# A change to a kernel

A Trainium2 kernel in Tile. Each change is traced through the code before it is run; then its result is given, and at the end why.

## The inputs

From the reference program:

~~~python
D_MODEL = 1024
BATCH = 1
SEQ = 512
DEPTH = 2
GRID_W = 64
CTX_LEN = 256
HEAD_DIM = 64
CONV_W = 512
CONV_K = 31
NA_HEADS = 8
NA_W = NA_HEADS * HEAD_DIM
NA_KH_MAX = 8
NA_KW = 16
NA_QCW = 16
NA_KCW = 32
NA_NCB = GRID_W // NA_QCW
GQA_Q_HEADS = 8
GQA_KV_HEADS = 2
GQA_Q_W = GQA_Q_HEADS * HEAD_DIM
GQA_KV_W = GQA_KV_HEADS * HEAD_DIM
Q_BLOCK = 128
N_BRANCH = 3
FFN_HIDDEN = ((8 * D_MODEL + 767) // 768) * 256
ROPE_THETA = 10000.0
EPS = 1e-6
NEG = -1e30
IN_SPLITS = (2 * CONV_W, NA_W, NA_W, NA_W, GQA_Q_W, GQA_KV_W, GQA_KV_W, N_BRANCH * D_MODEL)
IN_WIDTH = sum(IN_SPLITS)
kernel_name = "hybrid_conv_natten_gqa_diffusion_trunk"
_drawn_inputs = setup_inputs
def setup_inputs(seed: int = 0) -> dict:
    key = jax.random.key(seed)
    ks = jax.random.split(key, 23)
    L, D = DEPTH, D_MODEL
    def nrm(k, shape, s):
        return jax.random.normal(k, shape, jnp.float32) * s
    return {
        "x": nrm(ks[0], (BATCH, SEQ, D), 1.0),
        "c": nrm(ks[1], (BATCH, D), 1.0),
        "ctx": nrm(ks[2], (BATCH, CTX_LEN, D), 1.0),
        "c_ctx": nrm(ks[3], (D,), 1.0),
        "w_mod": nrm(ks[4], (L, D, 6 * D), 0.5 * D ** -0.5),
        "b_mod": nrm(ks[5], (L, 6 * D), 0.01),
        "norm1_g": 1.0 + nrm(ks[6], (L, D), 0.05),
        "norm2_g": 1.0 + nrm(ks[7], (L, D), 0.05),
        "w_in": nrm(ks[8], (L, D, IN_WIDTH), D ** -0.5),
        "conv_w": nrm(ks[9], (L, CONV_K, CONV_W), CONV_K ** -0.5),
        "conv_b": nrm(ks[10], (L, CONV_W), 0.01),
        "conv_ln_g": 1.0 + nrm(ks[11], (L, CONV_W), 0.05),
        "conv_ln_b": nrm(ks[12], (L, CONV_W), 0.01),
        "w_conv_out": nrm(ks[13], (L, CONV_W, D), CONV_W ** -0.5),
        "na_rpb": nrm(ks[14], (L, NA_HEADS, 2 * NA_KH_MAX - 1, 2 * NA_KW - 1), 0.1),
        "w_na_out": nrm(ks[15], (L, NA_W, D), NA_W ** -0.5),
        "q_norm_g": 1.0 + nrm(ks[16], (L, HEAD_DIM), 0.05),
        "k_norm_g": 1.0 + nrm(ks[17], (L, HEAD_DIM), 0.05),
        "w_gqa_out": nrm(ks[18], (L, GQA_Q_W, D), GQA_Q_W ** -0.5),
        "w_out": nrm(ks[19], (L, D, D), D ** -0.5),
        "w_ffn_in": nrm(ks[20], (L, D, 2 * FFN_HIDDEN), D ** -0.5),
        "w_ffn_out": nrm(ks[21], (L, FFN_HIDDEN, D), FFN_HIDDEN ** -0.5),
        "final_g": 1.0 + nrm(ks[22], (D,), 0.05),
    }
def setup_inputs(seed=0):
    import zlib
    import numpy as np
    out = dict(_drawn_inputs(seed))
    spreads = {}
    factors = {'b_mod': 4.298,
     'norm1_g': 6.256,
     'conv_b': 8.0,
     'conv_ln_g': 6.424,
     'conv_ln_b': 8.0,
     'na_rpb': 8.0,
     'q_norm_g': 8.0,
     'k_norm_g': 8.0}
    for name, (base, spread) in spreads.items():
        noise = np.random.default_rng([zlib.crc32(name.encode()), seed]).standard_normal(out[name].shape)
        drawn = base * np.exp(spread * noise) if base else spread * noise
        out[name] = __import__('jax').numpy.asarray(drawn.astype(out[name].dtype))
    for name, factor in factors.items():
        out[name] = (out[name] * factor).astype(out[name].dtype)
    return out
~~~

## The kernel

This version passes the check below. Parts that the changes do not touch are left out, as marked.

~~~python
from contextlib import ExitStack
import concourse.bass as bass
import concourse.tile as tile
from concourse import mybir
from concourse._compat import with_exitstack
from concourse.masks import make_identity
F32 = mybir.dt.float32
F32R = mybir.dt.float32r
AF = mybir.ActivationFunctionType
ALU = mybir.AluOpType
AX = mybir.AxisListType
PSUM = bass.MemoryType.PSUM
DRAM = bass.MemoryType.DRAM
PE = mybir.EngineType.PE
SP = mybir.EngineType.SP
P = 128
DEPTH = 2
D = 1024
KT = D // P
SEQ = 512
CTX = 256
TOK = SEQ + CTX
EPS = 1e-6
NEG = -1e30
NPRE = 3
SKEW = 3
NHID = 22
# ... lines 28 to 34 stand in the diff
NVEC = V_FINAL + 8
def f32(ap):
    return ap.bitcast(F32)
@with_exitstack
def trunk(es: ExitStack, tc: tile.TileContext, xin, cvec, vecs, gq, rope, wmod_s, wmod_r, w_in, w_gqa,
          rpb, w_br, w_out, w_fi, w_fo, out):
    nc = tc.nc
    act, dve, pool, pe, dma = nc.scalar, nc.vector, nc.gpsimd, nc.tensor, nc.sync
    cp = es.enter_context(tc.tile_pool(name="const", bufs=1))
    mp = es.enter_context(tc.tile_pool(name="main", bufs=1))
    dp = es.enter_context(tc.tile_pool(name="spill", bufs=1, space=DRAM))
    pp = es.enter_context(tc.tile_pool(name="psum", bufs=1, space=PSUM))
    NU = TUNE["nu"]
    def unit(name, dt=F32):
        return mp.tile([P, TOK], dt, tag="u", bufs=NU, name=name)
    def wide(name, dt=F32):
        return mp.tile([P, 816], dt, tag="U", bufs=6, name=name)
    def small(name, n):
        return mp.tile([P, n], F32, tag="sm%d" % n, bufs=8, name=name)
    PS_BUFS = dict(zip(("mm", "s", "t", "o"), TUNE["ps"]))
    def psum(tag, name):
        return pp.tile([P, 512], F32, tag=tag, bufs=PS_BUFS[tag], name=name)
    turn = [0]
    def psum_any(name):
        turn[0] += 1
        return psum(("mm", "s", "mm", "s", "s")[turn[0] % 5], name)
# ... lines 61 to 66 left out
    cT = cp.tile([P, KT, 2], F32, name="cT")
    dma.dma_start(cT, cvec)
    vec = cp.tile([P, NVEC], F32, name="vec")
    dma.dma_start(vec, vecs)
    cs = cp.tile([P, KT, 2], F32, name="cs")
    cth = cp.tile([P, KT, 2], F32, name="cth")
    act.activation(cth, cT, AF.Tanh, scale=0.5)
    dve.tensor_scalar(cth, cth, 0.5, 0.5, ALU.mult, ALU.add)
    dve.tensor_mul(cs, cth, cT)
    cs4 = cp.tile([P, KT, 4], F32R, name="cs4")
    dve.tensor_copy(cs4[:, :, 0:2], cs)
    dve.tensor_sub(cs4[:, :, 2:4], cs, f32(cs4[:, :, 0:2]))
    cs0 = cp.tile([P, KT, 4], F32, name="cs0")
# ... lines 80 to 83 left out
    mods = [cp.tile([P, 48, 2], F32, name="mods%d" % l) for l in range(DEPTH)]
    scl1 = [cp.tile([P, KT, 2], F32, name="scl1_%d" % l) for l in range(DEPTH)]
    scl2 = [cp.tile([P, KT, 2], F32, name="scl2_%d" % l) for l in range(DEPTH)]
    hlb = cp.tile([P, DEPTH * 4], F32, name="hlb")
    for l in range(DEPTH):
        dve.tensor_scalar(hlb[:, l * 4:l * 4 + 4], vec[:, l * V_LAYER + V_LB:l * V_LAYER + V_LB + 4],
                          0.5, None, ALU.mult)
    xd = dp.tile([KT, P, TOK], F32, name="xd")
    gd = [dp.tile([24, P, TOK], F32, name="gd%d" % l) for l in range(DEPTH)]
    od = [dp.tile([8, P, TOK], F32, name="od%d" % l) for l in range(DEPTH)]
# ... lines 94 to 97 left out
    def load_w(src, n):
        raw = mp.tile([P, 1024], F32, tag="wraw", bufs=TUNE["rb"], name="wraw")
        dma.dma_start(raw[:, :n], src)
        hi = mp.tile([P, 1024], F32R, tag="whi", bufs=TUNE["wb"], name="whi")
        lo = mp.tile([P, 1024], F32R, tag="wlo", bufs=TUNE["wb"], name="wlo")
        act.copy(hi[:, :n], raw[:, :n])
        last_lo[0] = dve.tensor_sub(lo[:, :n], raw[:, :n], f32(hi[:, :n])).ins
        return hi, lo
    def load_wk(src, k):
        hi, lo = load_w(src, k * P)
        return (hi[:, :k * P].rearrange("p (k f) -> p k f", k=k),
                lo[:, :k * P].rearrange("p (k f) -> p k f", k=k))
    def group_steps(ps, wk, ah, al, c0, c1):
        n = len(ah)
        i = 0
        for k in range(n):
            for w, a in ((wk[0], ah), (wk[0], al), (wk[1], ah)):
                pe.matmul(ps[:, :c1 - c0], w[:, k, :], a[k][:, c0:c1], start=i == 0, stop=i == 3 * n - 1)
                i += 1
            yield 3 * (c1 - c0)
    def drain(steps):
        for _ in steps:
            pass
    def group(*args):
        drain(group_steps(*args))
    def mods_start(sp, blk):
        st = {}
        def load(kk):
            raw = sp.tile([P, 1024], F32, tag="sraw", bufs=6, name="sraw")
            dma.dma_start(raw, wmod_s[blk, kk])
            st[kk] = [(cs0, raw)]
            if kk % 2 == 1:
                hi = sp.tile([P, 1024], F32R, tag="shi", bufs=3, name="shi")
                lo = sp.tile([P, 1024], F32R, tag="slo", bufs=3, name="slo")
                act.copy(hi, raw)
                dve.tensor_sub(lo, raw, f32(hi))
                st[kk] = [(cs4, hi), (cs4, lo)]
        def mul(kk):
            if kk == 0:
                st["ps"] = psum("mm", "mps")
            for i in range(2):
                k = kk * 2 + i
                for j, (c, w) in enumerate(st[kk]):
                    pe.matmul(st["ps"][0:4, :], c[:, k, :], w[:, i * 512:i * 512 + 512],
                              start=k + j == 0, stop=k == KT - 1 and j == 1)
        def fin():
            row = sp.tile([4, 512], F32, tag="srow", bufs=2, name="srow")
            act.copy(row, st["ps"][0:4, :])
            po = psum("t", "mpo")
# ... lines 147 to 157 left out
    def mods_rest(rp, l, blk, nv=2, on_pool=False):
        st = {}
        def piece(k):
            raw = rp.tile([P, 512], F32, tag="mraw", bufs=2, name="mraw")
            dma.dma_start(raw, wmod_r[l, blk, k])
            if k == 0:
                st["a"] = mp.tile([P, 2, 512], F32, tag="macc", bufs=1, name="macc")
            a = st["a"]
            for v in range(nv):
                c = cs[:, k, v:v + 1]
                if on_pool:
                    if k == 0:
                        pool.tensor_scalar(a[:, v, :], raw, c, 1.0, ALU.mult, ALU.mult)
                    else:
                        t = rp.tile([P, 512], F32, tag="mtmp", bufs=1, name="mtmp")
                        pool.tensor_scalar(t, raw, c, 1.0, ALU.mult, ALU.mult)
                        pool.tensor_add(a[:, v, :], a[:, v, :], t)
                elif k == 0:
                    dve.tensor_scalar(a[:, v, :], raw, c, None, ALU.mult)
                else:
                    dve.scalar_tensor_tensor(a[:, v, :], raw, c, a[:, v, :], ALU.mult, ALU.add)
        def fin():
            ps = psum("t", "mps")
            a = st["a"]
# ... lines 182 to 186 left out
            dve.tensor_tensor(mods[l][:, f0:f0 + 4, 0:nv],
                              ps[:, 0:8].rearrange("p (i v) -> p i v", v=2)[:, :, 0:nv],
                              lv(l, V_BM + f0, 4).unsqueeze(2).broadcast_to([P, 4, nv]), ALU.add)
        return [lambda k=k: piece(k) for k in range(KT)] + [None, None, fin]
    def make_scale(dst, l, goff, m0, nv=2):
        for v in range(nv):
            dve.scalar_tensor_tensor(dst[:, :, v], mods[l][:, m0:m0 + 8, v], 1.0, lv(l, goff, 8),
                                     ALU.add, ALU.mult)
    def col_power(acc, offs, scale, name):
        n = len(offs)
        ps = psum("t", "ss")
        for j, o in enumerate(offs):
            pe.matmul(ps[:, j:j + 1], acc[:, o:o + P], ones[:, 0:1], start=True, stop=True)
        return power(ps, n, scale, name)
    def power(ps, n, scale, name):
        v = small(name + "v", 24)
        dve.tensor_scalar(v[:, :n], ps[:, :n], scale, EPS, ALU.mult, ALU.add)
# ... lines 204 to 206 left out
    def bcast_diag(r, n):
        dg = unit("dg")
        dve.tensor_tensor(dg[:, :n * P].rearrange("p (n t) -> p n t", t=P),
                          ident.unsqueeze(1).broadcast_to([P, n, P]),
                          r[:, :n].unsqueeze(2).broadcast_to([P, n, P]), ALU.mult)
        return dg
    def bcast_mm(dg, n, tag, name):
        res = []
        for c0 in range(0, n * P, 512):
            c1 = min(c0 + 512, n * P)
            ps = psum(tag, name)
            pe.matmul(ps[:, :c1 - c0], ones, dg[:, c0:c1], start=True, stop=True)
            res.append((ps, c0, c1))
        return res
    def bcast_cols(r, n, tag, name):
        return bcast_mm(bcast_diag(r, n), n, tag, name)
    def square_acc(xt, acc, f, c0, c1):
        if f == 0:
            act.activation(acc[:, c0:c1], xt[:, c0:c1], AF.Square)
        else:
# ... lines 227 to 261 stand in the diff
          tc.manual_schedule(engines={PE, SP, mybir.EngineType.DVE, mybir.EngineType.Activation,
                                      mybir.EngineType.Pool})):
        acc = unit("acc")
        xts = []
        blks = [mods_start(sp, blk) for blk in (0, 2, 1, 3)]
        def load_x(f):
            xt = unit("x0")
            dma.dma_start(xt, xin[f])
            square_acc(xt, acc, f, 0, TOK)
            xts.append(xt)
        rb = unit("rb")
        st = {}
        def r_part(i):
            if i == 0:
                st["r"] = col_power(acc, [j * P for j in range(TOK // P)], 1.0 / D, "n")
            elif i == 1:
                st["dg"] = bcast_diag(st["r"], TOK // P)
            else:
                for ps, c0, c1 in bcast_mm(st["dg"], TOK // P, "s", "nbc"):
                    act.copy(rb[:, c0:c1], ps[:, :c1 - c0])
        xr = {}
        H = [], []
        def xr_part(k, eng):
            xr[k] = unit("xr")
            eng.tensor_mul(xr[k], xts[k], rb)
        def norm_part(k):
            h, lo = unit("hh", F32R), unit("hl", F32R)
            t = xr[k]
            for c0, c1, v in BOTH:
                sc, sh = scl1[0][:, k, v:v + 1], mods[0][:, k, v:v + 1]
                if v == 0:
                    dve.tensor_scalar(t[:, c0:c1], t[:, c0:c1], sc, sh, ALU.mult, ALU.add)
                else:
                    act.activation(t[:, c0:c1], t[:, c0:c1], AF.Identity, bias=sh, scale=sc)
            act.copy(h, t)
            dve.tensor_sub(lo, t, f32(h))
            H[0].append(h)
            H[1].append(lo)
        kv0 = [psum(q, "gq") for q in ("mm", "s", "s", "mm", "mm", "o")]
        def kv_part(k0):
            for k in range(k0, k0 + 4):
                wh, wl = w2_first[k // 4]
                o = (k % 4) * 256
                for t, ps in enumerate(kv0):
                    for i, (a, w) in enumerate(((H[0][k], wh), (H[0][k], wl), (H[1][k], wh))):
                        pe.matmul(ps[:, :256], a[:, t * P:(t + 1) * P], w[:, o:o + 256],
                                  start=k + i == 0, stop=k == KT - 1 and i == 2)
        order = ("x0 x1 x2 x3 x4 x5 x6 x7 s0 s1 s2 s3 t0 t1 r0 t2 t3 s4 s5 t4 f0 r1 t5 r2 p0 p2 p4 p6 d1 s6 s7 w0 t6 t7 d3 "
                 "s8 s9 t8 f1 d5 s10 s11 t9 t10 t11 s12 s13 n0 d7 s14 s15 t12 f2 n1 t13 t14 t15 n2 f3 n3 g0 n4 n5 n6 n7 g4")
        for q in order.split():
            kind, i = q[0], int(q[1:])
            if kind == "w":
                w2_first = [load_w(w_gqa[0, 2, i], 1024) for i in range(2)]
            elif kind == "x":
                load_x(i)
            elif kind == "r":
                r_part(i)
            elif kind == "n":
                norm_part(i)
            elif kind in "dp":
                xr_part(i, dve if kind == "d" else pool)
            elif kind == "f":
                blks[i][2]()
            elif kind == "g":
                kv_part(i)
            else:
                blks[i // 4]["st".index(kind)](i % 4)
    for l in range(DEPTH):
# ... lines 330 to 336 stand in the diff
                while n > 0 and bg:
                    b = bg.pop(0)
                    if b is None:
                        return
                    b()
                    n -= 1
        def bg_all():
            while bg:
                bg_step(len(bg))
        hh, hl = H
        mrg = {}
        def load_branch(sl):
            yield 0
            h, lo, o = unit("aoh", F32R), unit("aol", F32R), unit("aor")
            dma.dma_start(o[:, :TQ], od[l][sl - 4, :, :TQ])
            act.copy(h[:, :TQ], o[:, :TQ])
            dve.tensor_sub(lo[:, :TQ], o[:, :TQ], f32(h[:, :TQ]))
            mrg["o", sl] = (h, lo)
        def branch(f, b):
            fp, fi = f // 2, f % 2
            if fi == 0 or ("w", fp, b) not in mrg:
                mrg["w", fp, b] = load_wk(w_br[l, b, fp], 8)
            w = mrg["w", fp, b]
            if b == 0:
                mrg["y", f] = unit("ys")
            y = mrg["y", f]
            tg = unit("tg")
            dma.dma_start(tg[:, :TQ], gd[l][b * 8 + f, :, :TQ])
            wk = (w[0][:, fi * 4:fi * 4 + 4, :], w[1][:, fi * 4:fi * 4 + 4, :])
            src = [mrg["o", b * 4 + k] for k in range(4)]
            for c0, c1 in ranges(TQ):
                ps = psum_any("br")
                yield from group_steps(ps, wk, [q[0] for q in src], [q[1] for q in src], c0, c1)
                if b == 0:
                    dve.scalar_tensor_tensor(y[:, c0:c1], tg[:, c0:c1], 1.0, ps[:, :c1 - c0], ALU.add, ALU.mult)
                else:
# ... lines 373 to 378 stand in the diff
            dma.dma_start(rraw, rope)
            rr = rraw.rearrange("p (t z d) -> p t z d", t=6, z=2)
            tabs = []
            for i, sc in ((0, 0.125), (2, 1.0)):
                tb = unit("rtab")
                tv = tb.rearrange("p (t z d) -> p t z d", t=6, z=2)
                for z in range(2):
                    g = gt[:, i + z, :].unsqueeze(1).broadcast_to([P, 6, 64])
                    dve.scalar_tensor_tensor(tv[:, :, z, :], rr[:, :, z, :], sc, g, ALU.mult, ALU.mult)
                tabs.append(tv)
            def rope_norm(raw, tok0, ntok, nh, tab):
                n = ntok * nh
                sq = unit("rsq")
                act.activation(sq[:, :n * 64], raw[:, :n * 64], AF.Square)
                ss = small("rss", 24)
                dve.tensor_reduce(ss[:, :n], sq[:, :n * 64].rearrange("p (n d) -> p n d", d=64), AX.X, ALU.add)
                dve.tensor_scalar(ss[:, :n], ss[:, :n], 1.0 / 64, EPS, ALU.mult, ALU.add)
# ... lines 396 to 398 left out
                dve.tensor_tensor(rv, rv, r[:, :n].unsqueeze(2).broadcast_to([P, n, 64]), ALU.mult)
                r4 = raw.rearrange("p (t h d) -> p t h d", t=ntok, h=nh)
                tb = unit("rtb")
                t4 = tb[:, :n * 64].rearrange("p (t h d) -> p t h d", t=ntok, h=nh)
                nlat = 0
                for t in range(ntok):
                    if tok0 + t >= 4:
                        continue
                    nlat += 1
                    x5 = r4[:, t].rearrange("p h (z s d) -> p h z s d", z=2, s=2)
                    y5 = t4[:, t].rearrange("p h (z s d) -> p h z s d", z=2, s=2)
                    s5 = tab[:, tok0 + t, 1, :].rearrange("p (z s d) -> p z s d", z=2, s=2)
                    for s in range(2):
                        dve.tensor_tensor(
                            y5[:, :, :, s, :], x5[:, :, :, 1 - s, :],
                            s5[:, :, s, :].unsqueeze(1).broadcast_to([P, nh, 2, 16]), ALU.mult)
                for t in range(ntok):
                    cc = tab[:, tok0 + t, 0, :].unsqueeze(1).broadcast_to([P, nh, 64])
                    dve.tensor_tensor(r4[:, t], r4[:, t], cc, ALU.mult)
# ... lines 418 to 436 stand in the diff
                    act.copy(hi[:, c0:c1], ps[:, :n])
                    dve.tensor_sub(lo[:, c0:c1], ps[:, :n], f32(hi[:, c0:c1]))
                else:
                    act.activation(hi[:, c0:c1], ps[:, :n], AF.Copy, scale=scale)
                    dve.scalar_tensor_tensor(lo[:, c0:c1], ps[:, :n], scale, f32(hi[:, c0:c1]),
                                             ALU.mult, ALU.subtract)
            def stack_q(hi, lo, T):
                res = []
                for h in range(2):
                    q = unit("qs", F32R)
                    dma.dma_start(f32(q)[0:64, :T], f32(hi)[h * 64:h * 64 + 64, :T])
                    dma.dma_start(f32(q)[64:128, :T], f32(lo)[h * 64:h * 64 + 64, :T])
                    res.append(q)
                return res
            def stack_k(hi, lo):
                res = []
                for h in range(2):
                    pr = []
                    for src in (hi, lo):
                        k = unit("ks", F32R)
                        dma.dma_start(f32(k)[0:64], f32(src)[h * 64:h * 64 + 64])
                        dma.dma_start(f32(k)[64:128], f32(src)[h * 64:h * 64 + 64])
                        pr.append(k)
                    res.append(pr)
                return res
            def transpose_pair(src, T, tag):
                hi = unit("th", F32R)
                lo = unit("tl", F32R)
                for c0, c1 in ranges(T):
                    ps = psum(tag, "tp")
                    for t in range(c0 // P, c1 // P):
# ... lines 468 to 482 stand in the diff
                dve.tensor_tensor(gv[t // 3][:, t % 3, :, 1, :], vps, f32(gv[t // 3][:, t % 3, :, 0, :]),
                                  ALU.subtract)
            rope_norm(kraw, 0, 6, 2, tabs[1])
            gk = []
            def turn_k():
                gk.extend(stack_k(*transpose_pair(lambda t: kraw[:, t * P:(t + 1) * P], TOK, "s")))
            gq_st = {}
            plan = []
            def next_w():
                while len(plan) > 0 and len(ready) < 2:
                    ready.append(plan.pop(0)())
                return ready.pop(0)
            ready = []
            def gqa_q_chunk(ch):
                steps = []
                def tok(t):
                    if t == 0:
                        gq_st["w"] = load_gqa(ch) if ch == 0 else next_w()
                        gq_st["raw"] = [unit("qraw") for _ in range(2)]
                    ps = psum(FIRST[t % 5] if ch == 0 else "mm", "gq")
                    yield from gqa_steps(ps, gq_st["w"], t)
                    act.copy(gq_st["raw"][t // 3][:, (t % 3) * 256:(t % 3) * 256 + 256], ps[:, :256])
# ... lines 505 to 512 left out
                def turn_pair(pr):
                    yield 0
                    raw = gq_st["raw"]
                    hi, lo = transpose_pair(
                        lambda t: raw[t // 3][:, (t % 3) * 256 + pr * P:(t % 3) * 256 + pr * P + P], TQ,
                        "s" if ch == 0 else "mm")
                    gq_st[ch * 2 + pr] = stack_q(hi, lo, TQ)
                def rope_norm_q1(raw1):
                    rope_norm(raw1[:, 0:256], 3, 1, 4, tabs[0])
                def tok_fin(t):
                    yield from tok(t)
# ... lines 524 to 527 left out
            q0 = gqa_q_chunk(0)
            for step in q0[0]:
                drain(step())
            UW = TQ + 2 * PAD + (0 if last else PAD)
            YW = UW - 2 * PAD
            utiles, ytiles = [], []
            def utile(name):
                return wide(name)[:, :UW]
            def conv_taps(j, t):
                if t == 0:
                    ytiles.append(utile("y"))
                u, y = utiles[j], ytiles[j]
                w = lv(l, V_CW + j * TAPS + t)
                if t == 0:
                    dve.tensor_scalar(y[:, :YW], u[:, 0:YW], w, lv(l, V_CB + j), ALU.mult, ALU.add)
# ... lines 543 to 545 left out
            def glu_gate(j):
                sg = sgs[j] = unit("sg")
                wk = load_wk(w_in[l, 4 + j], KT)
# ... lines 549 to 553 left out
            def glu_value(j):
                sg = sgs[j]
# ... lines 556 to 560 left out
                wk = load_wk(w_in[l, j], KT)
# ... lines 562 to 574 left out
            def ln_bcast(dg, name):
                bc = bcast_mm(dg, len(offs), "mm", "lbc")
# ... lines 577 to 619 left out
                dve.scalar_tensor_tensor(y[:, :YW], y[:, :YW], lv(l, V_LG + j), ln["rb"][:, :YW],
                                         ALU.mult, ALU.mult)
# ... lines 622 to 650 left out
            def na_pair(p):
                st = {}
# ... lines 653 to 694 left out
            def gate(g):
                st = {}
# ... lines 697 to 708 left out
            def unit_s(u, qi):
                K = u["k"]
                for qt in (u["qt"][qi],):
# ... lines 712 to 719 left out
                    if u["kind"] == "na":
                        k0 = 64 * (0, 1, 3, 4)[qt]
# ... lines 722 to 733 left out
                    elif u["kind"] == "gqa":
                        s1 = psum("s", "s")
                        score(s1, 0, SEQ)
                        s2 = psum("s", "s")
# ... lines 738 to 755 left out
            def unit_t(u, qi):
                nk = u["w"] // P
# ... lines 758 to 771 left out
            def unit_v(u):
# ... lines 773 to 778 left out
                if u["kind"] == "na":
                    seq = [(u["v"][SEQ + (k - 2) * P][:, h], m[:, :, k, :], c, 256) for k in (2, 3) for m in (hv, lw)]
                    for qi, qt in enumerate(u["qt"]):
                        k0 = 64 * (0, 1, 3, 4)[qt]
                        seq += [(u["v"][k0 + k * P][:, h], m[:, qi, k, :], c + qi * P, P)
                                for k in (0, 1) for m in (hv, lw)]
                else:
                    nk = u["w"] // P
                    vs = u["v"]
                    seq = [(vs(k), m[:, :, k, :], c, 256) for k in range(nk) for m in (hv, lw)]
# ... lines 789 to 809 left out
            def head_units(kind, p, sub, get):
                res = []
# ... lines 812 to 819 left out
            def gqa_get(p, sub):
                def get(u):
# ... lines 822 to 824 left out
                    k0 = 4 if u["kind"] == "ctx" else 0
# ... lines 826 to 848 left out
            def add(steps, label=None):
# ... lines 850 to 871 left out
            q1 = gqa_q_chunk(1)
# ... lines 873 to 898 left out
            done, cur, spent, bg0 = [0], [None], [0], [0]
            cols = 3 * KT * (24 * TQ + NTQ * 256 + 4 * (TQ + 2 * TOK)) + 4 * 9 * P
            nu = len(units)
# ... lines 902 to 917 left out
            def pull(cols):
                while spent[0] < cols:
                    if advance() is None:
                        return
            AHEAD = TUNE["ahead"]
            def start(i, qi):
                if i >= nu:
                    return
                u = units[i]
                if qi == 0:
                    fill_to(need[units[min(i + AHEAD, nu - 1)]["need"]])
                    u["get"](u)
                unit_s(u, qi)
            with tc.manual_schedule(engines={PE}):
                for q in TUNE["seq"].split():
# ... lines 933 to 935 left out
                    elif kind == "v":
                        glu_value(i)
                    elif kind == "k":
                        turn_k()
                    elif kind == "q":
                        drain(q0[1][i]())
                    elif kind == "s":
                        start(i // 2, i % 2)
                    else:
                        bg_step(i)
                bg0[0] = len(bg)
                for i, u in enumerate(units):
                    a = cols * i // (nu - 3)
                    b = cols // (nu - 3)
# ... lines 950 to 960 left out
                    if i == nu - 4:
                        fill_to(att_fills)
                        bg_all()
                fill_to(len(fills))
        with tc.tile_pool(name="mrg%d" % l, bufs=1) as gp:
            for sl in (4, 5, 6):
                drain(load_branch(sl))
            yh, yl = [], []
            for f in range(KT):
                for b in ((1,) if f < NPRE else (0, 2, 1)):
                    drain(branch(f, b))
                y = mrg["y", f]
                h = gp.tile([P, TOK], F32R, tag="yhl", bufs=16, name="yh")
                lo = gp.tile([P, TOK], F32R, tag="yhl", bufs=16, name="yl")
                act.activation(h[:, :TQ], y[:, :TQ], AF.Copy, scale=0.5)
                dve.scalar_tensor_tensor(lo[:, :TQ], y[:, :TQ], 0.5, f32(h[:, :TQ]), ALU.mult, ALU.subtract)
                yh.append(h)
# ... lines 978 to 997 stand in the diff
                for blk in (10, 11):
                    bg += mods_rest(fp_, 0, blk)
                for blk in range(10):
                    bg += mods_rest(fp_, 1, blk, 2 if blk < 4 else 1)
                    if blk == 3:
                        bg.append(lambda: make_scale(scl1[1], 1, V_N1, 8))
                    if blk == 9:
                        bg.append(lambda: make_scale(scl2[1], 1, V_N2, 32, 1))
            else:
# ... lines 1007 to 1072 stand in the diff
    a = {k: np.asarray(v) for k, v in i.items()}
    perm = np.arange(SEQ).reshape(8, 8, 8).transpose(1, 0, 2).reshape(-1)
    def c(t):
        return np.ascontiguousarray(t)
    def fm(t):
        return t.T.reshape(KT, P, -1)
    d = {}
    d["xin"] = c(np.concatenate([fm(a["x"][0][perm]), fm(a["ctx"][0])], axis=2))
    d["cvec"] = c(np.stack([a["c"][0], a["c_ctx"]], -1).reshape(KT, P, 2).transpose(1, 0, 2))
    def cols(t, n):
        return t.reshape(n, P).T
    vs = []
    for l in range(L):
        vs += [cols(a["norm1_g"][l], 8), cols(a["norm2_g"][l], 8), cols(a["conv_b"][l], 4),
               cols(a["conv_ln_g"][l], 4), cols(a["conv_ln_b"][l], 4),
               a["conv_w"][l].reshape(TAPS, 4, P).transpose(2, 1, 0).reshape(P, 4 * TAPS),
               cols(a["b_mod"][l], 48)]
    vs.append(cols(a["final_g"], 8))
# ... lines 1091 to 1093 left out
    d["gq"] = c(np.broadcast_to(g4[:, None], (L, P, 4, 64)))
    freqs = np.power(np.float32(10000.0), -np.arange(0, 32, 2, dtype=np.float32) / np.float32(32))
    tabs = np.zeros((TOK, 2, 64), np.float32)
    tabs[:, 0] = 1.0
    for half, pos in ((0, perm // 64), (1, perm % 64)):
# ... lines 1099 to 1101 left out
        tabs[:SEQ, 0, b:b + 16] = co
        tabs[:SEQ, 0, b + 16:b + 32] = co
        tabs[:SEQ, 1, b:b + 16] = -si
        tabs[:SEQ, 1, b + 16:b + 32] = si
    d["rope"] = c(tabs.reshape(6, P, 2, 64).transpose(1, 0, 2, 3).reshape(P, TOK))
    wm = a["w_mod"]
    d["wmod_s"] = c(wm[0, :, :2048].reshape(4, 2, P, 4, 512).transpose(3, 0, 2, 1, 4).reshape(4, 4, P, 1024))
    d["wmod_r"] = c(wm.reshape(L, KT, P, 12, 512).transpose(0, 3, 1, 2, 4))
    def ftiles(w):
        n = w.shape[2] // P
        return w.reshape(L, KT, P, n, P).transpose(0, 3, 2, 1, 4).reshape(L, n, P, KT * P)
# ... lines 1113 to 1115 left out
    d["w_gqa"] = c(g.transpose(0, 4, 1, 3, 2, 5).reshape(L, 3, 2, P, 1024))
# ... lines 1117 to 1122 left out
    for n in (0, 1, 3):
# ... lines 1124 to 1129 left out
        pats.append(pad[:, :, dr, dc])
# ... lines 1131 to 1133 left out
    d["w_out"] = c(ftiles(a["w_out"]))
    d["w_fi"] = c(ftiles(a["w_ffn_in"]).reshape(L, 2, NHID, P, 1024).transpose(0, 2, 1, 3, 4))
    d["w_fo"] = c(a["w_ffn_out"].reshape(L, NHID, P, KT, P).transpose(0, 3, 2, 1, 4))
    return d, perm
def kernel(**inputs):
# ... lines 1139 to 1143 left out
    args = {k: nc.dram_tensor(k, v.shape, mybir.dt.from_np(v.dtype), kind="ExternalInput").ap()
            for k, v in arrays.items()}
    args["out"] = nc.dram_tensor("out", (KT, P, SEQ), F32, kind="ExternalOutput").ap()
# ... lines 1147 to 1150 left out
    res = np.empty((1, SEQ, D), np.float32)
    res[0, perm] = o.T
    return res
~~~

## The check

Each version is built for the chip and then run in the instruction-level simulator with its race detector on. The run must end, and the outputs must be finite and agree with the reference within bounds. A version can fail by a data race, a semaphore race, a deadlock, NaN or inf, wrong values, a read of memory that it has not written, or a refusal by the build. The simulator fills memory that was never written with NaN and refuses most reads of bytes that still belong to an earlier tile. Tile gives a tile its slot at its first write; tiles of one tag take their slots in the order in which the code first writes them, while other ready work may be reordered; a deadlock over slots is found when the kernel is built. The race detector takes semaphore waits and drains, with what follows from them, as order. Queue order serves between TensorE's matmuls and transposes, except in the row-tile case below; on another engine it does not order a compute instruction's write after an earlier compute instruction's read, whatever the distance. It also counts as data races, when nothing orders them, two engines on one PSUM bank and 32-partition quadrant, reads included; two matmuls from different row tiles of one tiling mode into one bank and quadrant; and two Pool instructions in which different Q7 cores both read or both write the same 16 partitions, the cores being counted from each operand's start partition. A wait on an engine's compute instruction covers its earlier compute instructions. Most reads of SBUF or PSUM bytes last written under another tensor's name are refused, padding included.

## Change 1, to the kernel above

~~~diff
--- before.py
+++ after.py
@@ -28,7 +28,7 @@
 HID_CHUNKS = ((0, 8), (8, 7), (15, 7))
 TAPS = 31
 PAD = 15
-TUNE = dict(nu=31, hid=14, ahead=0, ps=(3, 2, 2, 1), rb=2, seq="g0 v0 k0 b5 g1 q0 v1 b5 g2 s0 v2 s1 b5 g3 s2 v3 q1 b15 s3", ub=6, mp=False, bgp=1.2, gp=(4, 4, 4, 4), wb=3, bgi=1)
+TUNE = dict(nu=31, hid=14, ahead=0, ps=(3, 2, 2, 1), rb=2, seq="g0 v0 k0 b5 g1 q0 v1 b5 g2 s0 v2 s1 b5 g3 s2 v3 q1 b15 s3", ub=6, mp=False, bgp=1.2, gp=(4, 4, 4, 4), wb=3, hk=(3, 0, 2, 4, 2, 5))
 V_N1, V_N2, V_CB, V_LG, V_LB, V_CW, V_BM = 0, 8, 16, 20, 24, 28, 152
 V_LAYER = 200
 V_FINAL = DEPTH * V_LAYER
@@ -227,35 +227,53 @@
             sq = unit("sq")
             act.activation(sq[:, c0:c1], xt[:, c0:c1], AF.Square)
             dve.tensor_add(acc[:, c0:c1], acc[:, c0:c1], sq[:, c0:c1])
-    def norm_mod(xts, acc, segs, l, scl, m0, H=None):
-        lo_c, hi_c = segs[0][0], segs[-1][1]
-        n = (hi_c - lo_c) // P
-        r = col_power(acc, [lo_c + j * P for j in range(n)], 1.0 / D, "n")
-        bc = bcast_cols(r, n, "s", "nbc")
-        if H is None:
-            H = [], []
+    def seg_sums(acc, c0, c1):
+        return col_power(acc, [c0 + j * P for j in range((c1 - c0) // P)], 1.0 / D, "n")
+    def norm_seg(xts, r, seg, l, scl, m0, H):
+        c0, c1, v = seg
+        ps = bcast_cols(r, (c1 - c0) // P, "s", "nbc")[0][0]
         for k in range(KT):
             t = unit("nt")
             if len(H[0]) <= k:
                 H[0].append(unit("hh", F32R))
                 H[1].append(unit("hl", F32R))
             h, lo = H[0][k], H[1][k]
-            for c0, c1, v in segs:
-                ps, b0 = [(q, lo_c + q0) for q, q0, q1 in bc if lo_c + q0 <= c0 < lo_c + q1][0]
-                dve.scalar_tensor_tensor(t[:, c0:c1], xts[k][:, c0:c1], scl[:, k, v:v + 1],
-                                         ps[:, c0 - b0:c1 - b0], ALU.mult, ALU.mult)
-                sh = mods[l][:, m0 + k, v:v + 1]
-                act.activation(h[:, c0:c1], t[:, c0:c1], AF.Identity, bias=sh)
-                dve.scalar_tensor_tensor(lo[:, c0:c1], t[:, c0:c1], sh, f32(h[:, c0:c1]), ALU.add, ALU.subtract)
-        return H
+            dve.scalar_tensor_tensor(t[:, c0:c1], xts[k][:, c0:c1], scl[:, k, v:v + 1], ps[:, :c1 - c0],
+                                     ALU.mult, ALU.mult)
+            sh = mods[l][:, m0 + k, v:v + 1]
+            act.activation(h[:, c0:c1], t[:, c0:c1], AF.Identity, bias=sh)
+            dve.scalar_tensor_tensor(lo[:, c0:c1], t[:, c0:c1], sh, f32(h[:, c0:c1]), ALU.add, ALU.subtract)
+    def weave(gens, hooks):
+        live, n = list(gens), 0
+        while live:
+            live = [g for g in live if next(g, None) is not None]
+            if n in hooks:
+                hooks[n]()
+            n += 1
+    def skewed_out(segs, T, load, mul, done, norms):
+        s0, s1 = segs
+        whole = [s1, s0] if s0[2] != s1[2] else [(0, T, 0)]
+        n0 = KT - SKEW
+        wks = {}
+        for f in range(n0):
+            wk = load(f)
+            for q in whole:
+                drain(mul(f, wk, q))
+                done(f, q)
+        for f in range(n0, KT):
+            wks[f] = load(f)
+            drain(mul(f, wks[f], s0))
+            done(f, s0)
+        for f in range(n0, KT):
+            hooks = {}
+            if f == n0:
+                hooks = {TUNE["hk"][0]: norms[0][0]}
+            elif f == n0 + 1:
+                hooks = {TUNE["hk"][1]: norms[0][1]}
+            weave([mul(f, wks[f], s1)], hooks)
+            done(f, s1)
     def ranges(T):
         return [(c0, min(c0 + 512, T)) for c0 in range(0, T, 512)]
-    def skewed(segs, T, skew=True):
-        if not skew:
-            return [(f, q, None) for f in range(KT) for q in segs]
-        whole = segs if segs[0][2] != segs[1][2] else [(0, T, 0)]
-        res = [(f, q, None) for f in range(KT - SKEW) for q in whole]
-        return res + [(f, q, q if f == KT - 1 else None) for q in segs for f in range(KT - SKEW, KT)]
     BOTH = [(0, SEQ, 0), (SEQ, TOK, 1)]
     w2_first = []
     with (tc.tile_pool(name="start", bufs=1) as sp,
@@ -330,7 +348,7 @@
         last = l == DEPTH - 1
         TQ = SEQ if last else TOK
         NTQ = TQ // P
-        segs = [(0, 256, 0), (256, SEQ, 0)] if last else BOTH
+        segs = [(0, 256, 0), (256, SEQ, 0)] if last else [(SEQ, TOK, 1), (0, SEQ, 0)]
         bg = []
         def bg_step(n, after=None):
             with tc.issue_after(after or last_lo[0]):
@@ -373,6 +391,25 @@
                     dve.scalar_tensor_tensor(tg[:, c0:c1], tg[:, c0:c1], 1.0, ps[:, :c1 - c0], ALU.add, ALU.mult)
                     pool.tensor_add(y[:, c0:c1], y[:, c0:c1], tg[:, c0:c1])
         with tc.tile_pool(name="att%d" % l, bufs=1) as ap:
+            FIRST = ("mm", "s", "s", "mm", "s")
+            def load_gqa(ch):
+                return [load_w(w_gqa[l, ch, i], 1024) for i in range(2)]
+            def gqa_steps(ps, w2, t):
+                i = 0
+                for k in range(KT):
+                    wh, wl = w2[k // 4]
+                    o = (k % 4) * 256
+                    for a, w in ((hh, wh), (hh, wl), (hl, wh)):
+                        pe.matmul(ps[:, :256], a[k][:, t * P:(t + 1) * P], w[:, o:o + 256],
+                                  start=i == 0, stop=i == 3 * KT - 1)
+                        i += 1
+                    yield 3 * 256
+            if l:
+                w2 = load_gqa(2)
+                kv0 = [psum(q, "gq") for q in ("mm", "mm", "mm", "s", "o", "t")]
+                weave([gqa_steps(kv0[t], w2, t) for t in (4, 5)], {TUNE["hk"][4]: norms[1][0], TUNE["hk"][5]: norms[1][1]})
+                weave([gqa_steps(kv0[t], w2, t) for t in range(4)], {})
+                manual.__exit__(None, None, None)
             gt = ap.tile([P, 4, 64], F32, tag="gt", bufs=1, name="gt")
             dma.dma_start(gt, gq[l])
             rraw = unit("rraw")
@@ -418,19 +455,6 @@
                 if nlat:
                     w = nlat * nh * 64
                     dve.tensor_add(raw[:, :w], raw[:, :w], tb[:, :w])
-            FIRST = ("mm", "s", "s", "mm", "s")
-            def load_gqa(ch):
-                return [load_w(w_gqa[l, ch, i], 1024) for i in range(2)]
-            def gqa_steps(ps, w2, t):
-                i = 0
-                for k in range(KT):
-                    wh, wl = w2[k // 4]
-                    o = (k % 4) * 256
-                    for a, w in ((hh, wh), (hh, wl), (hl, wh)):
-                        pe.matmul(ps[:, :256], a[k][:, t * P:(t + 1) * P], w[:, o:o + 256],
-                                  start=i == 0, stop=i == 3 * KT - 1)
-                        i += 1
-                    yield 3 * 256
             def split2(ps, hi, lo, c0, c1, scale=None):
                 n = c1 - c0
                 if scale is None:
@@ -468,15 +492,10 @@
                         pe.transpose(ps[:, t * P - c0:t * P - c0 + P], src(t), ident)
                     split2(ps, hi, lo, c0, c1)
                 return hi, lo
-            w2 = load_gqa(2) if l else w2_first
             kraw = unit("kraw")
             gv = [unit("gv", F32R).rearrange("p (t h z d) -> p t h z d", t=3, h=2, z=2) for _ in range(2)]
             for t in range(6):
-                if l == 0:
-                    ps = kv0[t]
-                else:
-                    ps = psum(FIRST[t % 5], "gq")
-                    drain(gqa_steps(ps, w2, t))
+                ps = kv0[t]
                 act.copy(kraw[:, t * P:(t + 1) * P], ps[:, 0:P])
                 vps = ps[:, P:2 * P].rearrange("p (h d) -> p h d", h=2)
                 act.copy(gv[t // 3][:, t % 3, :, 0, :], vps)
@@ -978,20 +997,32 @@
                 yl.append(lo)
             xts = [unit("xn") for _ in range(KT)]
             acc = unit("acc")
-            H = None
-            wks = {}
-            for f, (c0, c1, v), end in skewed(segs, TQ):
-                if f not in wks:
-                    wks[f] = load_wk(w_out[l, f], KT)
-                xo = gp.tile([P, SEQ], F32, tag="xo", bufs=2, name="xo")
+            H = [], []
+            NL, XT, AC = l, xts, acc
+            def load_o(f):
+                return load_wk(w_out[l, f], KT)
+            def mul_o(f, wk, seg):
+                c0, c1, _ = seg
+                xo = mrg["xo", f, c0] = gp.tile([P, SEQ], F32, tag="xo", bufs=2, name="xo")
                 dma.dma_start(xo[:, :c1 - c0], xin[f, :, c0:c1] if l == 0 else xd[f, :, c0:c1])
-                ps = psum_any("wo")
-                group(ps, wks[f], yh, yl, c0, c1)
-                dve.scalar_tensor_tensor(xts[f][:, c0:c1], ps[:, :c1 - c0], mods[l][:, 16 + f, v:v + 1],
-                                         xo[:, :c1 - c0], ALU.mult, ALU.add)
-                square_acc(xts[f], acc, f, c0, c1)
-                if end:
-                    H = norm_mod(xts, acc, [end], l, scl2[l], 24, H)
+                ps = mrg["po", f, c0] = psum_any("wo")
+                yield from group_steps(ps, wk, yh, yl, c0, c1)
+            def done_o(f, seg):
+                c0, c1, v = seg
+                dve.scalar_tensor_tensor(XT[f][:, c0:c1], mrg["po", f, c0][:, :c1 - c0], mods[l][:, 16 + f, v:v + 1],
+                                         mrg["xo", f, c0][:, :c1 - c0], ALU.mult, ALU.add)
+                square_acc(XT[f], AC, f, c0, c1)
+            def norms_of(segs, scl, m0, nl):
+                res = []
+                for q in segs:
+                    st = {}
+                    res.append((lambda q=q, st=st: st.update(r=seg_sums(AC, q[0], q[1])),
+                                lambda q=q, st=st: norm_seg(XT, st["r"], q, nl, scl, m0, H)))
+                return res
+            manual = tc.manual_schedule(engines={PE})
+            manual.__enter__()
+            norms = norms_of(segs, scl2[l], 24, l)
+            skewed_out(segs, TQ, load_o, mul_o, done_o, norms)
         hh, hl = H
         with tc.tile_pool(name="ffn%d" % l, bufs=1) as fp_:
             if not last:
@@ -1007,66 +1038,103 @@
                 for blk in (10, 11):
                     bg += mods_rest(fp_, 1, blk, 1)
             slots = [6 if last else 3 * (NHID - 7) + 8 * 2]
+            hid = {}
+            def hidden(i):
+                if i not in hid:
+                    hid[i] = dict(sg=fp_.tile([P, TOK], F32, tag="sg", bufs=2, name="sg"),
+                                  h=fp_.tile([P, TOK], F32R, tag="hid", bufs=TUNE["hid"], name="hidh"),
+                                  lo=wide("hidl", F32R) if i % 2 else
+                                  fp_.tile([P, TOK], F32R, tag="hid", bufs=TUNE["hid"], name="hidl"))
+                return hid[i]
+            def gate_f(i, c0, c1, tag=None):
+                d = hidden(i)
+                if "wg" not in d:
+                    d["wg"] = load_wk(w_fi[l, i, 0], KT)
+                ps = psum(tag, "fg") if tag else psum_any("fg")
+                yield from group_steps(ps, d["wg"], hh, hl, c0, c1)
+                act.activation(d["sg"][:, c0:c1], ps[:, :c1 - c0], AF.Silu)
+            def up_f(i, c0, c1, tag=None):
+                d = hidden(i)
+                if "wu" not in d:
+                    d["wu"] = load_wk(w_fi[l, i, 1], KT)
+                ps = psum(tag, "fu") if tag else psum_any("fu")
+                yield from group_steps(ps, d["wu"], hh, hl, c0, c1)
+                sg, h, lo = d["sg"], d["h"], d["lo"]
+                dve.tensor_mul(sg[:, c0:c1], ps[:, :c1 - c0], sg[:, c0:c1])
+                act.copy(h[:, c0:c1], sg[:, c0:c1])
+                d["done"] = dve.tensor_sub(lo[:, c0:c1], sg[:, c0:c1], f32(h[:, c0:c1])).ins
+            def load_f(f):
+                wk = load_wk(w_fo[l, f, :, k0:k0 + nk, :], nk)
+                bg_step(-(-len(bg) // max(1, slots[0])))
+                slots[0] -= 1
+                return wk
+            def mul_f(f, wk, seg):
+                c0, c1, _ = seg
+                ps = mrg["pf", f, c0] = psum_any("fo")
+                yield from group_steps(ps, wk, gh, gl, c0, c1)
+            def done_f(f, seg):
+                c0, c1, v = seg
+                dve.scalar_tensor_tensor(XT[f][:, c0:c1], mrg["pf", f, c0][:, :c1 - c0], mods[l][:, 40 + f, v:v + 1],
+                                         XT[f][:, c0:c1], ALU.mult, ALU.add)
+                if lastc:
+                    square_acc(XT[f], AC, f, c0, c1)
+                    if not last and v == 0:
+                        dma.dma_start(xd[f, :, c0:c1], XT[f][:, c0:c1])
             for ci, (k0, nk) in enumerate(HID_CHUNKS):
                 lastc = ci == len(HID_CHUNKS) - 1
-                gh, gl = [], []
+                if ci == 0:
+                    for (c0, c1, _), tags, hooks in ((segs[0], "ott", {TUNE["hk"][2]: norms[1][0],
+                                                                      TUNE["hk"][3]: norms[1][1]}),
+                                                     (segs[1], ("mm",) * 3, {})):
+                        weave([gate_f(0, c0, c1, tags[0]), up_f(0, c0, c1, tags[1]), gate_f(1, c0, c1, tags[2])], hooks)
+                    manual.__exit__(None, None, None)
+                    for c0, c1 in ranges(TQ):
+                        drain(up_f(1, c0, c1))
                 for i in range(k0, k0 + nk):
-                    rs = [(c0, c1) for c0, c1, v in segs] if i < 3 else ranges(TQ)
-                    sg = fp_.tile([P, TOK], F32, tag="sg", bufs=2, name="sg")
-                    wk = load_wk(w_fi[l, i, 0], KT)
-                    for c0, c1 in rs:
-                        ps = psum_any("fg")
-                        group(ps, wk, hh, hl, c0, c1)
-                        act.activation(sg[:, c0:c1], ps[:, :c1 - c0], AF.Silu)
-                    wk = load_wk(w_fi[l, i, 1], KT)
-                    h = fp_.tile([P, TOK], F32R, tag="hid", bufs=TUNE["hid"], name="hidh")
-                    lo = (wide("hidl", F32R) if i % 2 else
-                          fp_.tile([P, TOK], F32R, tag="hid", bufs=TUNE["hid"], name="hidl"))
-                    for c0, c1 in rs:
-                        ps = psum_any("fu")
-                        group(ps, wk, hh, hl, c0, c1)
-                        dve.tensor_mul(sg[:, c0:c1], ps[:, :c1 - c0], sg[:, c0:c1])
-                        act.copy(h[:, c0:c1], sg[:, c0:c1])
-                        done = dve.tensor_sub(lo[:, c0:c1], sg[:, c0:c1], f32(h[:, c0:c1])).ins
-                    gh.append(h)
-                    gl.append(lo)
-                    if i >= TUNE["bgi"]:
-                        bg_step(-(-3 * len(bg) // max(1, slots[0])), done)
+                    if i >= 2:
+                        for c0, c1 in ranges(TQ):
+                            drain(gate_f(i, c0, c1))
+                        for c0, c1 in ranges(TQ):
+                            drain(up_f(i, c0, c1))
+                    if i >= 1:
+                        bg_step(-(-3 * len(bg) // max(1, slots[0])), hid[i]["done"])
                     slots[0] -= 3
-                if lastc:
-                    acc = unit("acc")
-                    bg_all()
-                    H = None
-                wks = {}
-                for f, (c0, c1, v), end in skewed(segs if lastc else [(c0, c1, v) for v, (c0, c1) in
-                                                                      enumerate(ranges(TQ))], TQ, lastc):
-                    if f not in wks:
-                        wks[f] = load_wk(w_fo[l, f, :, k0:k0 + nk, :], nk)
-                        bg_step(-(-len(bg) // max(1, slots[0])))
-                        slots[0] -= 1
-                    ps = psum_any("fo")
-                    group(ps, wks[f], gh, gl, c0, c1)
-                    dve.scalar_tensor_tensor(xts[f][:, c0:c1], ps[:, :c1 - c0], mods[l][:, 40 + f, v:v + 1],
-                                             xts[f][:, c0:c1], ALU.mult, ALU.add)
-                    if not lastc:
-                        continue
-                    square_acc(xts[f], acc, f, c0, c1)
-                    if not last:
-                        if v == 0:
-                            dma.dma_start(xd[f, :, c0:c1], xts[f][:, c0:c1])
-                        if end:
-                            H = norm_mod(xts, acc, [end], 1, scl1[1], 0, H)
-                    elif end:
-                        c0, c1, _ = end
-                        n = (c1 - c0) // P
-                        r = col_power(acc, [c0 + j * P for j in range(n)], 1.0 / D, "fn")
-                        ps = bcast_cols(r, n, "s", "fbc")[0][0]
-                        for q in range(KT):
+                gh = [hid[i]["h"] for i in range(k0, k0 + nk)]
+                gl = [hid[i]["lo"] for i in range(k0, k0 + nk)]
+                if not lastc:
+                    for f in range(KT):
+                        wk = load_f(f)
+                        for v, (c0, c1) in enumerate(ranges(TQ)):
+                            drain(mul_f(f, wk, (c0, c1, v)))
+                            done_f(f, (c0, c1, v))
+                    continue
+                AC = unit("acc")
+                bg_all()
+                H = [], []
+                manual = tc.manual_schedule(engines={PE})
+                manual.__enter__()
+                if not last:
+                    norms = norms_of(segs, scl1[1], 0, 1)
+                else:
+                    def final(q, st):
+                        c0, c1, _ = q
+                        ps = bcast_cols(st["r"], (c1 - c0) // P, "s", "fbc")[0][0]
+                        for k in range(KT):
                             o = unit("of")
-                            dve.scalar_tensor_tensor(o[:, :c1 - c0], xts[q][:, c0:c1],
-                                                     vec[:, V_FINAL + q:V_FINAL + q + 1], ps[:, :c1 - c0],
+                            dve.scalar_tensor_tensor(o[:, :c1 - c0], XT[k][:, c0:c1],
+                                                     vec[:, V_FINAL + k:V_FINAL + k + 1], ps[:, :c1 - c0],
                                                      ALU.mult, ALU.mult)
-                            dma.dma_start(out[q, :, c0:c1], o[:, :c1 - c0])
+                            dma.dma_start(out[k, :, c0:c1], o[:, :c1 - c0])
+                    norms = []
+                    for q in segs:
+                        st = {}
+                        norms.append((lambda q=q, st=st: st.update(r=seg_sums(AC, q[0], q[1])),
+                                      lambda q=q, st=st: final(q, st)))
+                skewed_out(segs, TQ, load_f, mul_f, done_f, norms)
+                if last:
+                    norms[1][0]()
+                    norms[1][1]()
+                    manual.__exit__(None, None, None)
 def layout(i):
     import numpy as np
     L = DEPTH
~~~

### Trace

1. The diff, hunk by hunk.
- TUNE: `bgi` goes and `hk=(3,0,2,4,2,5)` arrives.
- `norm_mod` splits into `seg_sums` (PSUM tag "t") and `norm_seg` (tag "s", units nt/hh/hl). `weave` and `skewed_out` replace `skewed`.
- Layer 0 `segs` become ctx first: `(512,768,1),(0,512,0)`.
- `load_gqa` and `gqa_steps` move up. For l=1, six `kv0` PSUM tiles (mm,mm,mm,s,o,t) are woven with `norms[1]`, then `manual` is closed.
- The kv loop reads `kv0[t]` in both layers.
- The w_out stage becomes closures, and a manual PE schedule opens.
- FFN: `hidden`, `gate_f`, `up_f`; a three-way weave for i=0,1; the last chunk goes through `skewed_out`.

2. Slots: PSUM mm=3, s=2, t=2, o=1; whi=3, wlo=3; xo=2; sg=2. Inside `manual`, PE work is taken as fixed in traced order, as the `start` block uses it. Every slot wait has to be met by something earlier in that order.

3. `weave` by hand. A generator over KT=8 tiles yields on n=0..7 with a nonzero int. On n=8 it runs its tail and returns None. Hooks are checked for n=0..8, so 3, 0, 2, 4, 2, 5 all fire. With nk=7 the range is 0..7, which still holds 3 and 0.

4. `skewed_out`, l=0, w_out. `s0=(512,768,1)`, `s1=(0,512,0)`, n0=5.
- f=0..4 run both segments. f=5..7 load wks[5..7], three whi/wlo slots exactly, and run s0.
- Does acc cover ctx before `seg_sums`? `done(7,s0)` precedes the last loop, and f=0 wrote both ranges through `Square`. It does.
- f=5, s1: the live "wo" tile holds at most one "s". The hook at n=3 takes one "t", which DVE frees in `power`.
- f=6, hook n=0: `norm_seg` takes one "s" beside at most one "s" for wo. Its matmul needs `dg`, which depends on `r` from f=5. Both s slots suffice.
- f=7 may wait on an "s" slot. DVE frees it in `norm_seg` or `done(6)`, neither needing a later PE instruction.
- xo is consumed by `done` straight after each mul, so 2 slots cycle.
- l=1: `whole=[(0,512,0)]`, then the halves; `mrg` keys with c0 0 or 256 are distinct per f.

5. Is `H` the right object? `norm_seg(..., H)` reads `H` late from the trunk scope. `H = [], []` is set before `norms_of`, and `hh, hl = H` aliases the lists filled at f=6. `norms[1][1]` in the FFN weave sees len 8 and writes the other columns of the same tiles. `AC` is likewise late-bound: it is still the w_out acc during ci=0 and is rebound at the last chunk before the new norms run. At l=1 the attention block runs `norms[1]` before `XT`, `AC` and `H` are rebound, so these refer to layer 0's results.

6. FFN weave, first segment, tags "o","t","t".
- n=0: `gate_f(0)` loads wg0, `up_f(0)` loads wu0, `gate_f(1)` loads wg1: three whi slots. The w_out weights were last read by matmuls earlier in PE order, so the slots free.
- PSUM after n=0: fg0 holds the "o" slot; fu0 and fg1 hold both "t" slots, each first written at n=0.
- n=2: the hook is `norms[1][0]`, which is `seg_sums`, then `col_power`, which takes `ps = psum("t", "ss")`. This is a third live "t" tile against `bufs=2`.
- Can a "t" slot free before the ss matmuls? fu0 is released after `dve.tensor_mul(sg, ps, sg)`, and fg1 after the `Silu`. Both follow the stop matmul at k=7, traced at n=7, after the ss matmuls at n=2.
- In traced PE order, ss waits for a slot, the slot waits for k=7, and k=7 sits behind ss. That is a cycle.

7. Does anything break the cycle? `manual.__enter__()` with `engines={PE}` came before `skewed_out` in the w_out stage, and `manual.__exit__` comes only after both weaves, so the hook lies inside. The count of PS_BUFS is checked again: `zip(("mm","s","t","o"), (3,2,2,1))` gives t=2. The string "ott" indexes to tags[0]="o", tags[1]="t", tags[2]="t". Only a reordering of PE work would let the two groups finish first, since they read only hh/hl columns of segs[0] and need nothing from ss. The existing order strings in `start` and `TUNE["seq"]` use `manual_schedule` to pin order. The same weave runs in both layers, and layer 0 meets it first.

8. Remaining FFN places. The n=4 hook takes an "s" slot, which is free. The second weave uses mm×3, three slots exactly. sg0 and sg1 fill both sg slots; at n=8 `gate_f(0)` writes sg0 before `up_f(0)` reads it, by list order. `up_f(1)` runs after the exit over `ranges(TQ)`, covering the columns that both `gate_f(1)` calls wrote. `hid[1]["done"]` is set before i=1 reads it. Its weight load needs a whi slot, freed at the end of the second weave.

9. Last chunk. `lastc`, `k0`, `nk`, `gh`, `gl` are late-bound to current values. `bg_all()` precedes the use of `scl1[1]`. The xd spill takes v==0 only, and layer 1 reads xd[f,:,0:512], written for f<5 by `whole` and for f≥5 by s1. The chunks that are not last pass v=0,1 for ranges (0,512),(512,768), as before. For the last layer, `final` runs for both halves, covering out columns 0..512.

10. Attention at l=1. The first weave uses kv0[4]="o" and kv0[5]="t", on tokens 4,5 (columns 512..768, ctx), already normed. The n=2 hook takes the second "t", which is free here. The n=5 hook takes an "s"; kv0[3] has no slot yet, as its first write comes later. The second weave takes mm×3 and one "s", and reads columns 0..512 that the hook wrote. w2 needs two whi slots, freed after the w_fo matmuls. This arrangement leaves a "t" spare, unlike step 6. `manual` was entered inside the ffn pool and is closed inside the att pool; the lines that handle this crossing are left out.

11. Operands. The `norm_seg` instructions have one PSUM tensor input each and match the removed ones in engine and dtype; Pool gains no PSUM operand. SBUF pools do not grow in tags or bufs.

12. Weighing. The one fault found is in step 6: "ott" holds both "t" banks through open accumulation groups while the n=2 hook needs a third for `col_power`, with PE order pinned. It arises on every schedule that honours traced PE order, and a slot deadlock is found at build, before any race or value check. A pass would need the scheduler to defer the ss matmuls past k=7. The forecast is a deadlock.

Verdict before the run: it deadlocks (chance of passing: 14 in 100).

### Result

The version deadlocked.

~~~text
DeadlockException: Deadlock detected!
Tile whi_9057 (needed by I-9059, InstTensorCopy from kernel.py::103) is waiting for a slot of tag 'whi' (without tag= or offset=, a tile's tag is its name) of pool 'main' (bufs=3); all of that tag's slots are held by whi_8830, whi_8840, whi_8853.
Tile mraw_9126 (needed by I-9127, InstDMACopy from kernel.py::162) is waiting for a slot of tag 'mraw' (without tag= or offset=, a tile's tag is its name) of pool 'ffn0' (bufs=2); all of that tag's slots are held by mraw_9117, mraw_9122.
Tile wraw_9207 (needed by I-9208, InstDMACopy from kernel.py::100) is waiting for a slot of tag 'wraw' (without tag= or offset=, a tile's tag is its name) of pool 'main' (bufs=2); all of that tag's slots are held by wraw_9055, wraw_9149.
Tile ss_8879 (needed by I-8880, InstMatmult from kernel.py::199) is waiting for a slot of tag 't' of pool 'psum' (bufs=2); all of that tag's slots are held by fg_8857, fu_8844.
If the tiles on a line above must be live at the same time, raise bufs= for their tag or give some of them another tag.
  line 1215, in kernel: with tile.TileContext(nc) as tc:
~~~

## Trying a fix

Step 6 found this fault: `fu_8844` and `fg_8857` are the two "t" tiles of "ott", and `ss_8879` at line 199 is the third. The `whi`, `wraw` and `mraw` lines are work queued behind it. A repair that keeps the hooks as they are and the fixed PE order must leave one "t" and one "s" free for the hooks; `gate_f(1)` can take an idle "mm".

~~~diff
--- before.py
+++ after.py
@@ -1084,5 +1084,5 @@
                 lastc = ci == len(HID_CHUNKS) - 1
                 if ci == 0:
-                    for (c0, c1, _), tags, hooks in ((segs[0], "ott", {TUNE["hk"][2]: norms[1][0],
+                    for (c0, c1, _), tags, hooks in ((segs[0], ("o", "t", "mm"), {TUNE["hk"][2]: norms[1][0],
                                                                       TUNE["hk"][3]: norms[1][1]}),
                                                      (segs[1], ("mm",) * 3, {})):
~~~

With one "t" held by `fu`, the `ss` tile of the n=2 hook takes the other, and the n=4 hook still finds an "s". The second weave wants three "mm" slots; the one held by `fg` of block 1 frees after its last matmul and `Silu`, both traced earlier. No bank or SBUF tile is added. The remaining risk is a second fault hidden by the deadlock in the last chunk or in the woven attention start of layer 1. Chance of passing: 80 in 100.

The patched version passed the check.

The pass confirms that freeing one "t" slot clears the deadlock, and no second fault showed; the patched version was not run on a chip. The patch cures the fault and keeps both weaves and hooks. The third "mm" group of the second weave can take its slot only after the `Silu` of the first weave's `gate_f(1)` has read it. "Are work queued behind it" was an inference: the message gives those waits no order. Raising `bufs` of "t" was no alternative, as 3+2+2+1 already fills the eight banks.

## Why change 1 failed

The deciding rule: a tile keeps its slot until its last access, which for the two "t" tiles here is a read. The readers that would free the two "t" slots need the last matmuls of their groups. Under `manual_schedule(engines={PE})` those matmuls stand behind the hook's own matmul, which waits for a slot.

`psum("t", "ss")` also stands in the kernel before the change. There the FFN groups came from `psum_any`, which gives only "mm" and "s", so none held "t".

On a chip. The build stops while the instructions are being ordered, so no program exists and nothing reaches a chip.

The trace in hindsight. Step 6 decided it and holds. Step 11 miscounts one operand detail: of the three `norm_seg` instructions per `k`, only the first `scalar_tensor_tensor` reads PSUM (`ps`), and the `Identity` activation and the `lo` subtraction read SBUF alone. This did not affect the forecast.

Step 7 left open whether the scheduler might defer a blocked matmul; the deadlock settles that it did not defer `ss`. Step 10 left open `manual` being entered in the ffn pool and closed in the att pool; the patched version keeps those lines, so the build accepts them. Its clause that the lines which handle this crossing are left out is false: every line from `manual.__enter__()` in the last chunk to `manual.__exit__` in the attention block is printed, and none of them treats the crossing specially.

To carry over. When several PSUM accumulation groups are interleaved under a fixed TensorE order and a hook with its own matmuls is inserted midway, count per tag the open groups plus the tiles of the hook that are live at the same time, those of helper functions included, against that tag's `bufs`. A slot released only after a matmul traced later than the hook cannot serve the hook.
